# A change to a kernel

A Trainium2 kernel in raw Bass. Each change is traced through the code before it is run; then its result is given, and at the end why.

## The inputs

From the reference program:

~~~python
D_MODEL = 1024
BATCH = 1
SEQ = 256
DEPTH = 2
N_MIXERS = 4
GRID_W = 64
CONV_K = 5
NORM_EPS = 1e-6
GDN_HEADS = 8
GDN_DK = 128
GDN_DV = 128
GDN_CHUNK = 64
GDN_QK = GDN_HEADS * GDN_DK
GDN_V = GDN_HEADS * GDN_DV
GDN_CONV_CH = 2 * GDN_QK + GDN_V
GDN_IN = GDN_CONV_CH + GDN_V + 4 * GDN_HEADS
SSD_INNER = 2 * D_MODEL
SSD_HEADDIM = 64
SSD_HEADS = SSD_INNER // SSD_HEADDIM
SSD_GROUPS = 4
SSD_STATE = 128
SSD_CHUNK = 64
SSD_BC = SSD_GROUPS * SSD_STATE
SSD_CONV_CH = SSD_INNER + 2 * SSD_BC
SSD_IN = SSD_INNER + SSD_CONV_CH + 2 * SSD_HEADS
SWA_HEADS = 16
SWA_KV_HEADS = 4
SWA_HEADDIM = 64
SWA_WINDOW = 128
SWA_IN = (SWA_HEADS + 2 * SWA_KV_HEADS) * SWA_HEADDIM
SWA_OUT = SWA_HEADS * SWA_HEADDIM
ROPE_THETA = 10000.0
NA_HEADS = 16
NA_HEADDIM = 64
NA_ROWS = 8
NA_COLS = 16
NA_WIDTH = NA_HEADS * NA_HEADDIM
NA_IN = 3 * NA_WIDTH
PEER_HEADS = 8
PEER_NKEYS = 128
PEER_EXPERTS = PEER_NKEYS * PEER_NKEYS
PEER_QDIM = 256
PEER_HALF = PEER_QDIM // 2
PEER_TOPK = 16
~~~

The reference program's inputs, by name, type and shape:

~~~text
x: float32 [1, 256, 1024]
norm_mix: float32 [2, 1024]
norm_ffn: float32 [2, 1024]
norm_final: float32 [1024]
gdn_w_in: float32 [1, 1024, 4128]
gdn_conv: float32 [1, 5, 3072]
gdn_a_log: float32 [1, 2, 8]
gdn_dt_bias: float32 [1, 2, 8]
gdn_norm: float32 [1, 128]
gdn_w_out: float32 [1, 1024, 1024]
ssd_w_in: float32 [1, 1024, 5184]
ssd_conv: float32 [1, 5, 3072]
ssd_conv_b: float32 [1, 3072]
ssd_a_log: float32 [1, 2, 32]
ssd_dt_bias: float32 [1, 2, 32]
ssd_d: float32 [1, 32]
ssd_norm: float32 [1, 2048]
ssd_w_out: float32 [1, 2048, 1024]
swa_w_in: float32 [0, 1024, 1536]
swa_sink: float32 [0, 16]
swa_w_out: float32 [0, 1024, 1024]
na_w_in: float32 [0, 1024, 3072]
na_rpb: float32 [0, 16, 15, 31]
na_w_out: float32 [0, 1024, 1024]
peer_w_q: float32 [2, 1024, 2048]
peer_keys: float32 [2, 8, 2, 128, 128]
peer_u: float32 [2, 16384, 1024]
peer_v: float32 [2, 16384, 1024]
~~~

## The kernel

This version passes the check below. Parts that the changes do not touch are left out, as marked.

~~~python
from contextlib import ExitStack
import numpy as np
import concourse.bass as bass
from concourse import mybir
F32 = mybir.dt.float32
F32R = mybir.dt.float32r
F16 = mybir.dt.float16
U32 = mybir.dt.uint32
ALU = mybir.AluOpType
ACT = mybir.ActivationFunctionType
AX = mybir.AxisListType
P = 128
# ... lines 13 to 24 left out
SH = 32
SP_ = 64
SG = 4
SR = SH // SG
SI = SH * SP_
SX = SI // P
SC = SX + 2 * SG
def xbc_tile(m):
    return SX + m if m < 2 * SG else m - 2 * SG
# ... lines 34 to 54 left out
def weight_stream(a):
# ... lines 56 to 67 left out
    for nb in range(SG):
        order += [(("sz", nb, k), a["ssd_z"][nb, k]) for k in range(KD // 2)]
# ... lines 70 to 72 left out
def hybrid_encoder(nc, a, out):
    order, at, tables = weight_stream(a)
    ctx = ExitStack()
    with ctx:
# ... lines 77 to 124 left out
        n_ms, n_root, n_inv, n_new, n_rstd, n_idle = (tiny(NT) for _ in range(6))
# ... lines 126 to 177 left out
        s_wg = take(KD, 2 * SH)
        s_wgs = [flat(p[:, :, :], "s t").rearrange("p (k c) -> p k c", k=KD) for p in p_ag]
        s_lg = take(T)
        s_bias, s_alog, s_nega, s_D = tiny(2 * SH), tiny(2 * SH), tiny(2 * SH), tiny(SH)
        s_dt, s_da, s_ac, s_nac = (tiny(NT, 2 * SH) for _ in range(4))
        over_g = cutter(g_scratch, 512)
        s_z, s_mx, s_ab = (over_g(NT, 2 * SH) for _ in range(3))
        s_ss, s_ms, s_root, s_inv, s_new, s_rstd = (tiny(NT, SG) for _ in range(6))
# ... lines 186 to 189 left out
        s_y = take(NT, SI)
        s_skip = take(NT, SI)
        s_CB = take(SG, NT, 2, P)
# ... lines 193 to 222 left out
        row = [flat(p_ag[0][i * SH:(i + 1) * SH, :, :], "s t") for i in range(2)]
        pick = sb("pick", [P, SH], F32R)[:, :]
        s_row = flat(p_ag[0][:, :, :], "s t")
        mask = flat(p_ag[1][:, :, :], "s t")
        x_loaded, small_loaded, gain_loaded = [sem(f"x{t}_loaded") for t in range(NT)], sem("small_loaded"), sem("gain_loaded")
# ... lines 228 to 231 left out
        hi_ready, lo_ready = sem("hi_ready"), sem("lo_ready")
# ... lines 233 to 242 left out
        SEM = {s: sem(s) for s in (
# ... lines 244 to 247 left out
            "s_cbps s_cb s_bc s_floor s_logdt masked s_zraw s_e s_sum s_m s_yps s_y s_ss s_mean s_root "
# ... lines 249 to 253 left out
        def _(sp):
            for t in range(NT):
                sp.dma_start(x_sb[:, t, :], a["x"][:, t, :]).then_inc(x_loaded[t], 16)
            def load_unit(n):
                if n >= RING:
                    sp.wait_ge(lo_ready, 2 * (n - RING + 1))
                sp.dma_start(ring[:, n % RING, :], order[n][1]).then_inc(landed[n % RING], 16)
            def load_tables(lyr):
                n0 = tables[lyr]
                U, V = a["peer_u"][lyr], a["peer_v"][lyr]
                def one(k, table, i, it=0, tiles=0):
                    sp.wait_ge(lo_ready, it * 8 + 2 * (n0 + k - RING + 1))
# ... lines 266 to 286 left out
        def _(pe):
# ... lines 288 to 293 left out
            def half(n, hf, it=0, step=0):
                pe.wait_ge(lo_ready, it * step + (2 * n + hf + 1))
# ... lines 296 to 521 left out
            def ssd():
                def turn_tok(gi):
                    pe.wait_ge(SEM["s_silued"], 2 * SG + 2 * gi + 2)
# ... lines 525 to 531 left out
                def decay_sums():
                    pe.wait_ge(SEM["s_da"], 1)
                    f, r = slice(0, SH), slice(SH, 2 * SH)
# ... lines 535 to 540 left out
                    mm(PS[7][0:SH, 0:P], s_da[:, 0, f], upper)
                    mm(PS[7][0:SH, P:2 * P], s_da[:, 0, f], ones, True, False)
                    mm(PS[7][0:SH, P:2 * P], s_da[:, 1, f], upper, False, True)
                    mm(PS[7][0:SH, 2 * P:3 * P], s_da[:, 1, r], ones, True, False)
                    mm(PS[7][0:SH, 2 * P:3 * P], s_da[:, 0, r], lower, False, True)
                    mm(PS[7][0:SH, 3 * P:4 * P], s_da[:, 1, r], lower).then_inc(SEM["s_cum"], 1)
                def products_cb(g):
                    pe.wait_ge(SEM["s_silued"], 2 * SG)
                    if g == 1:
                        pe.wait_ge(row_lo, 2)
                    if g >= 2:
                        pe.wait_ge(SEM["s_cb"], g - 1)
                    for st in range(NT):
                        last = mm(PS[6 + g % 2][:, st * T:(st + 1) * T], s_feat[:, SX + g, st * P:(st + 1) * P],
                                  s_feat[:, SX + SG + g, :])
                    last.then_inc(SEM["s_cbps"], 1)
                for m in range(SC):
                    if m >= CONV_BANKS:
                        pe.wait_ge(SEM["s_conved"], m - CONV_BANKS + 1)
                    by_channel(("sx", m), m % CONV_BANKS, None if m else 2)
                    if m == 1:
                        pe.wait_ge(SEM["wg_lo"], 2)
                        gate_logits(s_wgs, 2 * SH).then_inc(SEM["lg_ps"], 1)
                    if m == 2:
                        pe.wait_ge(SEM["lg_sb"], 2)
                        turn_logits(s_lg, 2 * SH).then_inc(SEM["gate_ps"], 1)
                    if m >= 11 and m % 2:
                        turn_tok((m - 11) // 2)
                    if m == 8:
                        decay_sums()
                    if 14 <= m <= 20 and m % 2 == 0:
                        products_cb((m - 14) // 2)
                pe.wait_ge(picks, 6)
                pe.wait_ge(row_lo, 2)
                pe.wait_ge(SEM["s_cumsb"], 1)
                pe.wait_ge(SEM["masked"], 6)
                def spread(h):
                    if h < 2:
                        pe.wait_ge(SEM["s_conved"], SC - 1 + h)
                    else:
                        pe.wait_ge(SEM["s_e"], h - 1)
                    for st in range(NT):
                        o = PS[2 * (h % 2) + st][:, 0:3 * P]
                        mm(o, pick[:, h:h + 1].to_broadcast([P, P]), s_row[:, st * P:(st + 3) * P], True, False)
                        diagonal, masks = (v.rearrange("p (b i) -> p b i", b=3)[:, 0:3:2, :] for v in (o, mask[:, 0:3 * P]))
                        last = mm(diagonal, mask[:, 3 * P:4 * P], masks, False, True)
                    last.then_inc(SEM["s_bc"], 1)
                def y_head(h):
                    q = h // 4
                    if h % 4 == 0 and q >= 2:
                        pe.wait_ge(SEM["s_y"], q - 1)
                    pe.wait_ge(SEM["s_m"], h + 1)
                    x0, x1 = (s_tok[:, t, h * SP_:(h + 1) * SP_] for t in range(NT))
                    for t in range(NT):
                        o = PS[4 + q % 2][:, t * T + h % 4 * SP_:t * T + (h % 4 + 1) * SP_]
                        mm(o, s_M[:, h % 3, 0, t, :], x0, True, False)
                        last = mm(o, s_M[:, h % 3, 1, 1 - t, :], x1, False, True)
                    last.then_inc(SEM["s_yps"], 1)
                def gate_half(h):
                    nb, q, kk = h // SR, h // 2 % (KD // 2), h % 2
                    k = 2 * q + kk
                    if k == 0:
                        pe.wait_ge(SEM["s_zraw" if nb else "s_cb"], 2 * nb if nb else SG)
                    s = half(at[("sz", nb, q)], kk)
                    for t in range(NT):
                        last = part_mm(PS[6 + t][:, :], lambda p: hT[p][:, k, t * P:(t + 1) * P],
                                       lambda p: w_part[p][:, s, :], k == 0, k == KD - 1)
                    last.then_inc(half_used, 1)
                spread(0)
                gate_half(0)
                for h in range(SH):
                    if h % SR:
                        gate_half(h)
                    if h + 1 < SH:
                        spread(h + 1)
                    if h == 0:
                        turn_tok(SX // 2 - 1)
                    if h == 3:
                        pe.wait_ge(SEM["s_toksb"], SX // 2)
                    if h >= 3:
# ... lines 621 to 629 stand in the diff
                        pe.wait_ge(oT_lo, 4 + gi - 3)
                    for kk in range(2):
                        for t in range(NT):
                            k = 2 * gi + kk
# ... lines 634 to 641 stand in the diff
                    if k % 2 == 0:
# ... lines 643 to 648 stand in the diff
                        turn_y(k // 2 + 3)
            def first_queries(lyr):
                def query(m):
                    return PS[4 + m][:, 0:T]
                def by_high_raw(m, hf, kks):
                    s = half(at[("pq", lyr, m)], hf)
                    for kk in kks:
                        k = KD // 2 * hf + kk
                        if m == 0:
                            pe.wait_ge(raw_hi, KD * lyr + k + 1)
                        for p in range(2):
                            mm(query(m), w_part[p][:, s, kk * P:(kk + 1) * P], hT[0][:, k, :], k == 0 and p == 0, False)
                def by_low_raw(m, hf):
                    s = half(at[("pq", lyr, m)], hf)
                    for kk in range(KD // 2):
                        k = KD // 2 * hf + kk
                        pe.wait_ge(raw_lo, KD * lyr + k + 1)
                        last = mm(query(m), w_part[0][:, s, kk * P:(kk + 1) * P], hT[1][:, k, :], False, k == KD - 1)
                    last.then_inc(half_used, 1)
                pe.wait_ge(x_added, 8 * lyr + 2)
                turn_raw(0)
                turn_raw(1)
                by_high_raw(0, 0, (0, 1))
                pe.wait_ge(x_added, 8 * lyr + 4)
                turn_raw(2)
                by_high_raw(0, 0, (2, 3))
                turn_raw(3)
                by_high_raw(0, 1, range(KD // 2))
                by_high_raw(1, 0, range(KD // 2))
                by_low_raw(0, 0)
                by_low_raw(0, 1)
                by_high_raw(1, 1, range(KD // 2))
                by_low_raw(1, 0)
                by_low_raw(1, 1)
            def wide_columns(bank, n, it=0, step=0):
                for hf in range(2):
                    s = half(n, hf, it, step)
                    for kk in range(KD // 2):
                        k = KD // 2 * hf + kk
                        cols = slice(kk * P, (kk + 1) * P)
                        mm(PS[bank][:, :].rearrange("p (e t) -> p e t", e=2), w_part[0][:, s, cols], hT_parts[:, :, k, :], k == 0, False)
                        last = mm(PS[bank][:, 0:T], w_part[1][:, s, cols], hT[0][:, k, :], False, k == KD - 1)
                    last.then_inc(half_used, 1)
            def route(lyr):
                first_queries(lyr)
                for m in range(2, HP):
                    pe.wait_ge(SEM["p_q"], HP * lyr + m - 1)
                    if m == RSTD_AT:
                        pe.wait_ge(rstd_ready, lyr + 1)
                        for t in range(NT):
                            last = mm(PS[6][:, t * P:(t + 1) * P], n_rstd[:, t:t + 1].to_broadcast([P, P]), ident)
                        last.then_inc(rstd_spread, 1)
                    wide_columns(4 + m % 2, at[("pq", lyr, m)])
                pe.wait_ge(SEM["p_q"], HP * (lyr + 1))
                pe.wait_ge(n_scaled, 1 + KD * lyr)
                pe.wait_ge(keys_loaded, 16 * (lyr + 1))
                for g in range(8):
                    t, first_head = g // 2 % 2, 8 * (g // 4) + 4 * (g % 2)
                    if g >= 4:
                        pe.wait_ge(SEM["p_s"], 8 * lyr + g - 3)
                    for e in range(4):
                        hp = first_head + e
                        last = mm(PS[4 + g % 4][:, e * P:(e + 1) * P], p_qT[:, hp, t * P:(t + 1) * P], p_kT[:, hp, :])
                    last.then_inc(SEM["p_sps"], 1)
            def wide_hidden(lyr, i, n, it=0):
                if i >= 4:
                    pe.wait_ge(SEM["p_gelu"], it * 4 + (P * lyr + i - 3))
                wide_columns(i % 4, n, it, 8)
            def hidden(lyr, i, n, it=0, tiles=0):
                if WIDE <= i < WIDE + 2:
                    pe.wait_ge(SEM["p_gelu"], P * lyr + i - 3)
# ... lines 720 to 791 left out
        def _(dve):
# ... lines 793 to 807 left out
            def norm_stats(i):
# ... lines 809 to 813 left out
                link(dve.tensor_tensor(n_inv, n_inv, n_root, ALU.mult))
                link(dve.tensor_tensor(n_new, n_inv, n_root, ALU.mult))
                link(dve.scalar_tensor_tensor(n_rstd, n_new, 3.0, n_inv, ALU.subtract, ALU.mult))
            def norm(i):
                norm_stats(i)
                for b in range(4):
                    for t in range(NT):
                        c = slice(2 * b * P, 2 * (b + 1) * P)
# ... lines 822 to 863 left out
            def rest_of_half(n, hf, it=0, step=0):
                dve.wait_ge(hi_ready, it * step + (2 * n + hf + 1))
                s = (2 * n + hf) % SPLIT
                dve.tensor_tensor(w_part[1][:, s, :], ring[:, n % RING, hf * 512:(hf + 1) * 512],
                                  w_part[0][:, s, :].bitcast(F32), ALU.subtract).then_inc(lo_ready, 1)
# ... lines 869 to 1035 left out
                link(dve.tensor_tensor(new, inv, root, ALU.mult))
                link(dve.tensor_scalar(new, new, -0.5, 1.5, ALU.mult, ALU.add))
                link(dve.tensor_tensor(rstd, new, inv, ALU.mult))
                for b in (0, 2, 1, 3):
                    dve.wait_ge(SEM["g_og"], b + 1)
                    v = g_og[:, 4 * b:4 * b + 4, :]
                    dve.tensor_tensor(v, v, wide(rstd[:, 4 * b:4 * b + 4], P), ALU.mult).then_inc(o_ready, 1)
                for gi in range(4):
                    rest_of_oT(0, gi)
                residual(at[("go", GH - 1)])
            def ssd():
                def gate_input():
                    dve.wait_ge(SEM["gate_ps"], 2)
                    logits = PS[3][:, T:T + 128].rearrange("p (t c) -> p t c", t=NT)
                    link(dve.tensor_tensor(s_z, logits, rows(s_bias, NT), ALU.add))
                    link(dve.tensor_scalar(s_mx, s_z, 0.0, None, ALU.max))
                    dve.scalar_tensor_tensor(s_ab, s_mx, -2.0, s_z, ALU.mult, ALU.add).then_inc(SEM["gateb"], 1)
                def gate_output():
                    dve.wait_ge(SEM["gact"], 2)
                    link(dve.tensor_tensor(s_dt, s_mx, s_ab, ALU.add))
                    dve.scalar_tensor_tensor(s_da, s_dt, -1.0, rows(s_nega, NT), ALU.mult, ALU.mult).then_inc(SEM["s_da"], 1)
                    dve.tensor_scalar(s_z, s_dt, 1.0e-37, None, ALU.max).then_inc(SEM["s_floor"], 1)
                def tok_copy(gi):
                    dve.wait_ge(SEM["s_tokps"], gi + 1)
                    dve.tensor_copy(s_tok[:, :, gi * T:(gi + 1) * T],
                                    PS[4 + gi % 2][:, :].rearrange("p (t w) -> p t w", t=NT)).then_inc(SEM["s_toksb"], 1)
                def cb_copy(g):
                    dve.wait_ge(SEM["s_cbps"], g + 1)
                    v = PS[6 + g % 2][:, :].rearrange("p (q i) -> p q i", i=P)
                    dve.tensor_copy(s_CB[:, g, :, 0, :], v[:, 0:4:3, :])
                    dve.tensor_copy(s_CB[:, g, :, 1, :], v[:, 1:3, :]).then_inc(SEM["s_cb"], 1)
                for m in range(SC):
                    conv(m, s_acc, s_conv, SEM["s_centred"], SEM["s_conved"], xbc_tile(m))
                    if m >= 13 and m % 2:
                        tok_copy((m - 13) // 2)
                    if m >= 16 and m % 2 == 0:
                        cb_copy((m - 16) // 2)
                    if m == 1:
                        dve.wait_ge(SEM["lg_ps"], 2)
                        dve.tensor_copy(s_lg[0:2 * SH, :], PS[3][0:2 * SH, 0:T]).then_inc(SEM["lg_sb"], 1)
                    if m == 2:
                        gate_input()
                    if m == 6:
                        gate_output()
                    if m == 10:
                        dve.wait_ge(SEM["s_cum"], 1)
                        dve.tensor_copy(flat(s_ac, "t c"), PS[3][:, 0:128]).then_inc(SEM["s_cumsb"], 1)
                    if m == 12:
                        make_mask()
                    if m == 14:
                        rest_of_rows(1, SH, s_row[SH:2 * SH, :])
                    if m == 18:
                        dve.wait_ge(SEM["s_logdt"], 1)
                        dve.wait_ge(SEM["s_cumsb"], 1)
                        dve.tensor_tensor(s_nac, s_nac, s_ac, ALU.subtract).then_inc(SEM["s_nac"], 1)
                tok_copy(SX // 2 - 2)
                tok_copy(SX // 2 - 1)
                dve.wait_ge(SEM["s_cb"], SG)
                def weigh(h):
                    dve.wait_ge(SEM["s_sum"], h + 1)
                    if h >= 3:
                        dve.wait_ge(SEM["s_yps"], h - 2)
                    dve.tensor_tensor(s_M[:, h % 3], s_CB[:, h // SR], s_E[:, h % 3, :, 0:2, :], ALU.mult).then_inc(SEM["s_m"], 1)
                def four_out(q):
                    dve.wait_ge(SEM["s_yps"], 4 * (q + 1))
                    dve.wait_ge(SEM["s_skip"], NT * (q // 2 + 1))
                    v = slice(q * T, (q + 1) * T)
                    dve.tensor_tensor(s_y[:, :, v], PS[4 + q % 2][:, :].rearrange("p (t w) -> p t w", t=NT), s_skip[:, :, v],
                                      ALU.add).then_inc(SEM["s_y"], 1)
                def gate_out(g):
                    dve.wait_ge(half_used, 2 * (at[("sz", g, 3)] + 1))
                    for t in range(NT):
# ... lines 1108 to 1121 stand in the diff
                def root_of(gs, nth):
                    dve.wait_ge(SEM["s_root"], nth)
                    polish(*(v[:, :, gs] for v in (s_ms, s_root, s_inv, s_new, s_rstd)))
                def scale_group(g):
                    for t in range(NT):
# ... lines 1127 to 1140 stand in the diff
                    dve.wait_ge(SEM["s_zs"], NT * (SG - 1) + t + 1)
                    dve.tensor_tensor(v, v, s_siluz[:, t, (SG - 1) * 512:], ALU.mult).then_inc(SEM["s_yg"], 1)
                scale_group(1)
                mean_of(late)
                root_of(late, 2)
                rest_of_oT(4, 2)
                rest_of_oT(4, 3)
                scale_group(2)
                scale_group(SG - 1)
                for gi in range(4, SX // 2):
                    rest_of_oT(4, gi)
                residual(at[("so", SX - 1)])
            def top16(rows4, spend, ns):
                def all_four(op):
                    for values, top, idx in rows4:
                        last = op(values, top, idx)
                    return last
                link(all_four(lambda v, top, idx: dve.max(top[:, 0:8], v)))
                spend(ns)
                all_four(lambda v, top, idx: dve.max_index(idx[:, 0:8], top[:, 0:8], v))
                spend(ns + 330)
                link(all_four(lambda v, top, idx: dve.match_replace(v, top[:, 0:8], v, NEG)))
                spend(ns + 330)
                link(all_four(lambda v, top, idx: dve.max(top[:, 8:16], v)))
                spend(ns)
                link(all_four(lambda v, top, idx: dve.max_index(idx[:, 8:16], top[:, 8:16], v)))
                spend(ns + 330)
            def route(lyr):
                lane_in_bank, second_in_bank = PS[6][:, 0:TOPK], PS[6][:, T:2 * T]
                summed, ahead = [0], [TOPK_AHEAD]
                def sum_tile(i):
                    dve.wait_ge(SEM["p_low"], WIDE * lyr + i + 1)
                    v = PS[i % 4][:, 0:T]
                    dve.tensor_tensor(v, v, p_T[:, i % 4, :], ALU.add).then_inc(SEM["p_sum"], 1)
                def spend(ns):
                    ahead[0] -= ns
                    while ahead[0] <= 0 and summed[0] < WIDE:
                        sum_tile(summed[0])
                        summed[0] += 1
                        ahead[0] += TOPK_PER_TILE
                for g in range(8):
                    t, first_head = g // 2 % 2, 8 * (g // 4) + 4 * (g % 2)
                    dve.wait_ge(SEM["p_s"], 8 * lyr + g + 1)
                    top16([(p_s[:, t, hp, :], p_top[:, t, hp, :], p_idx[:, t, hp, :])
                           for hp in range(first_head, first_head + 4)], spend, 1120)
                link(dve.tensor_copy(flat(p_idxf, "t h k"), flat(p_idx, "t h k")))
                halves = p_top.rearrange("p t (h e) k -> p (t h) e k", e=2)
                first = halves[:, :, 0, :].rearrange("p h (k o) -> p h k o", o=1)
                dve.tensor_copy(second_in_bank.rearrange("p (h k) -> p h k", h=NT * PH), halves[:, :, 1, :]).then_inc(SEM["p_ranked"], 1)
                dve.wait_ge(SEM["p_ranked"], lyr + 1)
                second = second_in_bank.rearrange("p (h o k) -> p h o k", h=NT * PH, o=1)
                grid = [P, PH, TOPK, TOPK]
                for t in range(NT):
                    hs = slice(t * PH, (t + 1) * PH)
                    link(dve.tensor_tensor(p_cand[:, hs, :].rearrange("p h (a b) -> p h a b", a=TOPK),
                                           first[:, hs].to_broadcast(grid), second[:, hs].to_broadcast(grid), ALU.add))
                    spend(2700)
                for r0 in range(0, NT * PH, 4):
                    top16([(p_cand[:, r, :], p_best[:, r, :], p_pos[:, r, :]) for r in range(r0, r0 + 4)], spend, 1660)
                dve.tensor_tensor(p_gate, p_best, p_best[:, :, 0:1].to_broadcast([P, NT * PH, TOPK]),
                                  ALU.subtract).then_inc(SEM["p_ex"], 1)
                link(dve.tensor_scalar(p_ab[:, 0], p_pos, 4, None, ALU.logical_shift_right))
                link(dve.tensor_scalar(p_ab[:, 1], p_pos, 15, None, ALU.bitwise_and))
                link(dve.tensor_copy(flat(p_abf, "e h k"), flat(p_ab, "e h k")))
                spend(4200)
                link(dve.tensor_copy(lane_in_bank, const[:, C_IOTA, 0:TOPK]))
                hot = p_hot.rearrange("p h (k a) -> p h k a", a=TOPK)
                idx = p_idxf.rearrange("p t (h e) k -> p (t h) e k", e=2)
                full = [P, 2, TOPK, TOPK]
                lane = lane_in_bank.rearrange("p (o q k) -> p o q k", o=1, q=1)
                def pair_in_bank(h):
                    return PS[(4, 5, 7)[h // 2 % 3]][:, :].rearrange("p (h k a) -> p h k a", h=2, a=TOPK)
                def in_pairs(heads, op):
                    for h in heads:
                        last = op(h, slice(h, h + 2))
# ... lines 1216 to 1292 left out
            def experts(lyr):
# ... lines 1294 to 1312 left out
                dve.wait_ge(lo_ready, 2 * (n1 + 2))
# ... lines 1314 to 1321 left out
            dve.memset(n_root, 1.0).then_inc(root_primed, 1)
# ... lines 1323 to 1341 left out
        def _(act):
# ... lines 1343 to 1355 left out
            def norm_squares(i):
                if not i:
                    act.wait_ge(root_primed, 1)
                act.activation(n_idle, n_root, ACT.Sqrt)
# ... lines 1360 to 1370 left out
                act.activation(n_root, n_ms, ACT.Sqrt).then_inc(n_rooted, 1)
# ... lines 1372 to 1389 left out
            def rows_out(heads):
                copy(row[0][0:heads, :], PS[7][0:heads, :]).then_inc(row_hi, 1)
                copy(pick[0:SH, :], const[0:SH, C_EYE, 0:SH]).then_inc(picks, 1)
                copy(pick[SH:2 * SH, :], const[SH:2 * SH, C_EYE, SH:2 * SH]).then_inc(picks, 1)
                copy(pick[2 * SH:P, :], const[2 * SH:P, C_EYE, 0:SH]).then_inc(picks, 1)
# ... lines 1395 to 1397 left out
            def gdn():
# ... lines 1399 to 1408 left out
                def silu(m):
                    act.wait_ge(SEM["g_conved"], m + 1)
                    act.activation(g_feat[:, m, :], g_acc[:, m % 4, :], ACT.Silu).then_inc(SEM["g_silued"], 1)
                act.wait_ge(small_loaded, 16 * N_SMALL)
                for m in range(GC):
# ... lines 1414 to 1419 left out
                    if m in (1, 2, 4, 6):
                        s = slice((m - 1 if m < 3 else m // 2) * 8, (m if m < 3 else m // 2 + 1) * 8)
# ... lines 1422 to 1442 left out
                act.activation(g_root, g_ms, ACT.Sqrt).then_inc(SEM["g_root"], 1)
# ... lines 1444 to 1478 left out
                        pick_xt(n + 1)
                    x_out(n)
                    if n == GB:
                        z_out(1, 6)
                    if n in (2 * GB, 2 * GB + 1):
                        split(z + n)
                act.wait_ge(SEM["g_zraw"], 2 * NT)
                for t in range(NT):
                    act.activation(g_siluz[:, t, :], g_siluz[:, t, :], ACT.Silu).then_inc(SEM["g_zs"], 1)
                for i, q4 in enumerate(quads):
                    act.wait_ge(SEM["g_S1ps"], i + 1)
                    copy(g_S[:, 4 * q4:4 * q4 + 4, :], PS[4 + q4][:, :].rearrange("p (s d) -> p s d", s=4)).then_inc(SEM["g_S1"], 1)
                for i, q4 in enumerate(quads):
                    d, h0 = q4 // 2, 4 * (q4 % 2)
                    act.wait_ge(SEM["g_RQ"], i + 1)
                    for e in range(4):
                        s = d * GH + h0 + e
                        last = copy(g_inter[:, 4 * q4 + e, :], PS[4 + q4][:, e * P:(e + 1) * P], g_egq[:, 1 - d, s:s + 1])
                    last.then_inc(SEM["g_int"], 1)
                act.activation(n_idle, n_root, ACT.Sqrt)
                for b in range(0, 4, 2):
                    act.wait_ge(SEM["g_O"], b + 1)
                    for s in range(4 * b, 4 * b + 4):
                        last = act.activation(g_sq[:, s, :], g_o[:, s, :], ACT.Square, accum_out=g_ss[:, 0, s:s + 1])
                    last.then_inc(SEM["g_osum"], 1)
                act.wait_ge(SEM["g_omean"], 1)
                act.activation(g_root[:, 0, :], g_ms[:, 0, :], ACT.Sqrt).then_inc(SEM["g_oroot"], 1)
                for b in range(4):
                    act.wait_ge(oT_psum, b + 1)
                    copy(hT[0][:, 2 * b:2 * b + 2, :], PS[b][:, :].rearrange("p (e t) -> p e t", e=2)).then_inc(oT_ready, 1)
                for k in range(GH - 1):
                    split(at[("go", k)] + 2)
            def ssd():
                def silu(m):
                    act.wait_ge(SEM["s_conved"], m + 1)
                    c = xbc_tile(m)
                    act.activation(s_feat[:, c, :], s_acc[:, m % 4, :], ACT.Silu, bias=s_cbias[:, c:c + 1]).then_inc(SEM["s_silued"], 1)
                for m in range(SC):
                    split_half(at[("sx", m)] + 2, 0)
                    act.wait_ge(half_used, 2 * (at[("sx", m)] + 1))
                    c = xbc_tile(m)
                    copy(s_acc[:, m % 4, :], PS[m % CONV_BANKS][:, 0:T], s_conv[:, c, 2:3]).then_inc(SEM["s_centred"], 1)
                    split_half(at[("sx", m)] + 2, 1)
                    if m:
                        silu(m - 1)
                    if m == 3:
                        act.wait_ge(SEM["gateb"], 2)
                        act.activation(s_nega, s_alog, ACT.Exp)
                        act.activation(s_ab, s_ab, ACT.Exp).then_inc(SEM["gexp"], 1)
                    if m == 5:
                        softplus_tail(s_ab, SEM["gexp"], 2).then_inc(SEM["gact"], 1)
                    if m == 13:
                        act.wait_ge(SEM["s_cum"], 1)
                        rows_out(SH)
                    if m == 15:
                        act.wait_ge(SEM["s_floor"], 1)
                        act.activation(s_nac, s_z, ACT.Ln).then_inc(SEM["s_logdt"], 1)
                silu(SC - 1)
                act.activation(n_idle, n_root, ACT.Exp)
                act.wait_ge(SEM["s_nac"], 1)
                def group_gate(g):
                    for t in range(NT):
                        v = s_siluz[:, t, g * 512:(g + 1) * 512]
                        if g < SG - 1:
                            act.wait_ge(SEM["s_zraw"], NT * g + t + 1)
                            act.activation(v, v, ACT.Silu).then_inc(SEM["s_zs"], 1)
                        else:
                            act.wait_ge(half_used, 2 * (at[("sz", g, 3)] + 1))
                            act.activation(v, PS[6 + t][:, :], ACT.Silu).then_inc(SEM["s_zs"], 1)
                def group_squares(g):
                    for t in range(NT):
                        act.wait_ge(SEM["s_yg"], 2 * g + t + 1)
# ... lines 1551 to 1556 stand in the diff
                        act.wait_ge(SEM["s_m"], h - 2)
                    e, b0, b1 = s_E[:, h % 3], PS[2 * (h % 2)], PS[2 * (h % 2) + 1]
                    act.activation(flat(e[:, 0, 0:2, :], "s i"), b0[:, 0:2 * P], ACT.Exp, bias=s_nac[:, 0, h:h + 1])
                    act.activation(e[:, 0, 2, :], b0[:, 2 * P:3 * P], ACT.Exp, bias=s_nac[:, 0, SH + h:SH + h + 1])
                    act.activation(e[:, 1, 0, :], b1[:, 0:P], ACT.Exp, bias=s_nac[:, 1, h:h + 1])
# ... lines 1562 to 1587 stand in the diff
                    if k == 1:
                        y_out(2)
                        y_out(3)
                    elif k % 2 and k // 2 + 3 < SX // 2:
                        y_out(k // 2 + 3)
            def route(lyr):
                for m in range(HP):
                    split_half(at[("pq", lyr, m)] + 2, 0)
                    act.wait_ge(half_used, 2 * (at[("pq", lyr, m)] + 1))
                    if m < 2:
                        copy(p_qT[:, m, :], PS[4 + m][:, 0:T]).then_inc(SEM["p_q"], 1)
                    else:
                        copy(p_qT[:, m, :], PS[4 + m % 2][:, T:2 * T]).then_inc(SEM["p_qlow"], 1)
                    split_half(at[("pq", lyr, m)] + 2, 1)
                act.wait_ge(n_scaled, KD * (lyr + 1))
                for b in range(KD // 2):
                    copy(flat(hT[0][:, 2 * b:2 * b + 2, :], "k t"), PS[b][:, :]).then_inc(scaled_hi, 1)
                act.wait_ge(rstd_ready, lyr + 1)
                for g in range(8):
                    t, first_head = g // 2 % 2, 8 * (g // 4) + 4 * (g % 2)
                    act.wait_ge(SEM["p_sps"], 8 * lyr + g + 1)
                    copy(p_s[:, t, first_head:first_head + 4, :], PS[4 + g % 4][:, :].rearrange("p (e k) -> p e k", e=4),
                         n_rstd[:, t:t + 1]).then_inc(SEM["p_s"], 1)
            def experts(lyr):
                n0 = tables[lyr]
                n1 = n0 + P
                def early(i):
                    split_half(n0 + i + 2, 0)
                    act.wait_ge(half_used, 2 * (n0 + i + 1))
                    act.activation(p_map[:, i, :], PS[i % 2][:, 0:T], ACT.Gelu).then_inc(SEM["p_gelu"], 1)
                    split_half(n0 + i + 2, 1)
                def late(i, it=0):
                    split_half(n0 + i + 2, 0, it, 8)
                    act.wait_ge(half_used, it * 8 + 2 * (n0 + i + 1))
                    act.activation(PS[i % 2][:, 0:T], PS[i % 2][:, 0:T], ACT.Gelu).then_inc(SEM["p_gelu"], 1)
                    split_half(n0 + i + 2, 1, it, 8)
                def row_of(i, it):
                    return flat(p_map[:, bass.ds(it * 4 + i, 1), :], "i t") if not isinstance(it, int) else p_map[:, i, :]
                def wide_gelu(i, it=0):
                    act.wait_ge(SEM["p_sum"], it * 4 + (WIDE * lyr + i + 1))
                    act.activation(row_of(i, it), PS[i % 4][:, 0:T], ACT.Gelu).then_inc(SEM["p_gelu"], 1)
                def wide(i, it=0):
                    split_half(n0 + i + 2, 0, it, 8)
                    act.wait_ge(half_used, it * 8 + 2 * (n0 + i + 1))
                    copy(p_T[:, i % 4, :], PS[i % 4][:, T:2 * T]).then_inc(SEM["p_low"], 1)
                    split_half(n0 + i + 2, 1, it, 8)
                    if i >= 2:
                        wide_gelu(i - 2, it)
                def row_of_ones(i, it):
                    return copy(row_of(EARLY + i, it).rearrange("p (c j) -> p c j", j=P),
                                const[:, C_ONE:C_ONE + 1, :].to_broadcast([P, 2, P]))
                for i in range(4):
                    wide(i)
                with act.Fori(0, FIRST_ONE // 4 - 1) as it:
                    for i in range(4, 8):
                        wide(i, it)
                with act.Fori(0, (SECOND_ONE - FIRST_ONE) // 4) as it:
                    for i in range(4):
                        wide(FIRST_ONE + i, it)
                        row_of_ones(i, it)
                act.wait_ge(SEM["p_ranked"], lyr + 1)
                with act.Fori(0, (LAST_ONE - SECOND_ONE) // 4) as it:
                    for i in range(4):
                        wide(SECOND_ONE + i, it)
                        row_of_ones(SECOND_ONE - FIRST_ONE + i, it).then_inc(SEM["p_ones"], 1)
                for i in range(LAST_ONE, WIDE):
                    wide(i)
                for i in range(WIDE - 2, WIDE):
                    wide_gelu(i)
                for i in range(WIDE, EXP_AT):
                    early(i)
                act.wait_ge(SEM["p_ex"], lyr + 1)
                act.activation(p_gate, p_gate, ACT.Exp).then_inc(SEM["p_exd"], 1)
                for i in range(EXP_AT, EARLY):
                    early(i)
                def weighed_row(it, q, first=False):
                    if not first or q >= 2:
                        act.wait_ge(SEM["p_mapps"], it * 16 + (T * lyr + 4 * q - 4))
                    nth = bass.ds(it * 4 + q, 1)
                    high, low = (p_A[:, 4 * (q % 2) + 3, e, :] for e in range(2))
                    act.activation(high, iota, ACT.Abs, bias=p_minus_key[:, nth]).then_inc(SEM["p_dist"], 1)
                    act.wait_ge(SEM["p_dist"], it * 8 + (T // 2 * lyr + 2 * q + 1))
                    act.activation(high, high, ACT.Relu, bias=p_T[:, 2, bass.ds(it * 16 + (4 * q + 3), 1)],
                                   scale=p_minus[:, nth]).then_inc(SEM["p_dist"], 1)
                    act.wait_ge(SEM["p_dist"], it * 8 + (T // 2 * lyr + 2 * q + 2))
                    copy(low, high, p_ratio[:, nth]).then_inc(SEM["p_hotS"], 1)
                def hidden_and_rows(it, first=False, last=False):
                    for q in (0, 2):
                        for i in (EARLY + 1 + q, EARLY + 2 + q):
                            if isinstance(it, int):
                                late(4 * it + i)
                            else:
                                late(i, it)
# ... lines 1681 to 1685 left out
                late(EARLY)
# ... lines 1687 to 1691 left out
                for i in range(EARLY + 1 + T // 4, P):
                    late(i)
# ... lines 1694 to 1712 left out
        def _(pool):
# ... lines 1714 to 1726 left out
            def rest_of_unit(n, it=0, step=0):
                for hf in range(2):
                    pool.wait_ge(hi_ready, it * step + (2 * n + hf + 1))
                    s = (2 * n + hf) % SPLIT
                    pool.tensor_tensor(w_part[1][:, s, :], ring[:, n % RING, hf * 512:(hf + 1) * 512],
                                       w_part[0][:, s, :].bitcast(F32), ALU.subtract).then_inc(lo_ready, 1)
# ... lines 1733 to 1743 left out
            def split_gates(wg, parts, hi, lo, nth):
                pool.tensor_copy(parts[0], wg).then_inc(hi, 1)
                pool.wait_ge(hi, nth)
# ... lines 1747 to 1750 left out
            for b in range(GB):
                pool.wait_ge(SEM["g_Ah"], 2 * (b + 1))
                s = slice(4 * b, 4 * b + 4)
# ... lines 1754 to 1777 left out
            pool.wait_ge(lo_ready, 2 * at[("sx", 0)])
# ... lines 1779 to 1784 left out
            rest_of_units(at[("sx", 2)], at[("sz", 0, 2)])
            pool.wait_ge(SEM["s_silued"], SC)
            pool.dma_start(s_gain, a["ssd_norm"].partition_broadcast(P)).then_inc(gain_loaded, 16)
            def skip(g):
                pool.wait_ge(SEM["s_toksb"], 2 * g + 2)
                for t in range(NT):
                    v = slice(g * 512, (g + 1) * 512)
                    pool.tensor_tensor(s_skip[:, t, v].rearrange("p (h d) -> p h d", h=SR),
                                       s_tok[:, t, v].rearrange("p (h d) -> p h d", h=SR),
                                       wide(s_D[:, g * SR:(g + 1) * SR], SP_), ALU.mult).then_inc(SEM["s_skip"], 1)
            for h in range(SH):
                pool.wait_ge(SEM["s_e"], h + 1)
                e = s_E[:, h % 3]
                pool.tensor_tensor(e[:, :, 0, :], e[:, :, 0, :], e[:, :, 2, :], ALU.add).then_inc(SEM["s_sum"], 1)
                if h % SR == 1:
                    skip(h // SR)
                if h > SR and h % SR == 5:
                    g = h // SR - 1
                    pool.wait_ge(SEM["s_y"], 2 * (g + 1))
                    for t in range(NT):
                        pool.wait_ge(SEM["s_zs"], 2 * g + t + 1)
                        v = s_y[:, t, g * 512:(g + 1) * 512]
                        pool.tensor_tensor(v, v, s_siluz[:, t, g * 512:(g + 1) * 512], ALU.mult).then_inc(SEM["s_yg"], 1)
            pool.wait_ge(lo_ready, 2 * at[("so", 2)])
# ... lines 1809 to 1857 left out
~~~

## The check

Each version is built for the chip and then run in the instruction-level simulator with its race detector on. The run must end, and the outputs must be finite and agree with the reference within bounds. A version can fail by a data race, a semaphore race, a deadlock, NaN or inf, wrong values, a read of memory that it has not written, or a refusal by the build. The simulator fills memory that was never written with NaN and refuses most reads of bytes that still belong to an earlier tile.

## Change 1, to the kernel above

~~~diff
--- before.py
+++ after.py
@@ -621,9 +621,6 @@
                         y_head(h - 3)
                     if h and h % SR == 0:
                         gate_half(h)
-                y_head(SH - 3)
-                y_head(SH - 2)
-                y_head(SH - 1)
                 def turn_y(gi):
                     pe.wait_ge(o_ready, 4 + NT * (gi // 2 + 1))
                     if gi >= 4:
@@ -634,8 +631,12 @@
                             last = pe.transpose(PS[gi % 4][:, (2 * kk + t) * P:(2 * kk + t + 1) * P],
                                                 s_y[:, t, k * P:(k + 1) * P], ident)
                     last.then_inc(oT_psum, 1)
+                y_head(SH - 3)
+                y_head(SH - 2)
+                pe.wait_ge(SEM["s_e"], SH - 1)
                 turn_y(0)
                 turn_y(1)
+                y_head(SH - 1)
                 pe.wait_ge(SEM["s_y"], 2 * SG)
                 pe.wait_ge(SEM["s_zs"], NT * SG)
                 for k in range(SX):
@@ -643,6 +644,7 @@
                         pe.wait_ge(oT_lo, 4 + k // 2 + 1)
                     out_row("so", k, SX)
                     if k == 1:
+                        pe.wait_ge(SEM["s_e"], SH)
                         turn_y(2)
                         turn_y(3)
                     elif k % 2 and k // 2 + 3 < SX // 2:
@@ -1108,14 +1110,6 @@
                         dve.tensor_copy(s_siluz[:, t, g * 512:(g + 1) * 512], PS[6 + t][:, :]).then_inc(SEM["s_zraw"], 1)
                 def gate_rest(h):
                     rest_of_half(at[("sz", 0, 0)] + h // 2 + 2, h % 2)
-                dve.wait_ge(lo_ready, 2 * at[("sz", 0, 2)])
-                for h in range(SH):
-                    gate_rest(h)
-                    if h % SR == SR - 1 and h < SH - 1:
-                        gate_out(h // SR)
-                    weigh(h)
-                    if h >= 6 and h % 4 == 3:
-                        four_out(h // 4 - 1)
                 def mean_of(gs):
                     dve.wait_ge(SEM["s_ss"], NT * gs.stop)
                     dve.tensor_scalar(s_ms[:, :, gs], s_ss[:, :, gs], 1.0 / 512, EPS, ALU.mult, ALU.add).then_inc(SEM["s_mean"], 1)
@@ -1127,14 +1121,25 @@
                         v = s_y[:, t, g * 512:(g + 1) * 512]
                         dve.scalar_tensor_tensor(v, v, s_rstd[:, t, g:g + 1], s_gain[:, g * 512:(g + 1) * 512],
                                                  ALU.mult, ALU.mult).then_inc(o_ready, 1)
-                early, late = slice(0, SG - 1), slice(SG - 1, SG)
-                mean_of(early)
-                root_of(early, 1)
-                dve.wait_ge(gain_loaded, 16)
-                scale_group(0)
-                four_out(2 * SG - 1)
+                early, late = slice(0, SG // 2), slice(SG // 2, SG)
+                dve.wait_ge(lo_ready, 2 * at[("sz", 0, 2)])
+                for h in range(SH):
+                    gate_rest(h)
+                    if h % SR == SR - 1 and h < SH - 1:
+                        gate_out(h // SR)
+                    weigh(h)
+                    if h >= 6 and h % 4 == 3:
+                        four_out(h // 4 - 1)
+                    if h == SH - 8:
+                        mean_of(early)
+                    if h == SH - 5:
+                        root_of(early, 1)
+                        dve.wait_ge(gain_loaded, 16)
+                    if h == SH - 4:
+                        scale_group(0)
                 rest_of_oT(4, 0)
                 rest_of_oT(4, 1)
+                four_out(2 * SG - 1)
                 for t in range(NT):
                     v = s_y[:, t, (SG - 1) * 512:]
                     dve.wait_ge(SEM["s_y"], 2 * SG)
@@ -1551,6 +1556,9 @@
                         act.activation(s_junk, s_y[:, t, g * 512:(g + 1) * 512], ACT.Square,
                                        accum_out=s_ss[:, t, g:g + 1]).then_inc(SEM["s_ss"], 1)
                         act.wait_ge(SEM["s_ss"], 2 * g + t + 1)
+                def roots(gs, nth):
+                    act.wait_ge(SEM["s_mean"], nth)
+                    act.activation(s_root[:, :, gs], s_ms[:, :, gs], ACT.Sqrt).then_inc(SEM["s_root"], 1)
                 for h in range(SH):
                     act.wait_ge(SEM["s_bc"], h + 1)
                     if h >= 3:
@@ -1562,26 +1570,24 @@
                     act.activation(flat(e[:, 1, 1:3, :], "s i"), b1[:, P:3 * P], ACT.Exp, bias=s_nac[:, 1, SH + h:SH + h + 1]
                                    ).then_inc(SEM["s_e"], 1)
                     if h == SH - 1:
-                        act.activation(n_idle, n_root, ACT.Sqrt)
+                        act.activation(n_idle, n_root, ACT.Silu)
                     split_half(at[("sz", 0, 0)] + h // 2 + 2, h % 2)
                     if h > SR and h % SR == 2:
                         group_gate(h // SR - 1)
+                    if h == SH - 6:
+                        roots(slice(0, SG // 2), 1)
                     if h > SR and h % SR == 7:
                         group_squares(h // SR - 1)
-                def roots(gs, nth):
-                    act.wait_ge(SEM["s_mean"], nth)
-                    act.activation(s_root[:, :, gs], s_ms[:, :, gs], ACT.Sqrt).then_inc(SEM["s_root"], 1)
-                roots(slice(0, SG - 1), 1)
-                group_gate(SG - 1)
                 def y_out(gi):
                     act.wait_ge(oT_psum, 4 + gi + 1)
                     b = gi % 4
                     copy(hT[0][:, 2 * b:2 * b + 2, :], PS[b][:, :].rearrange("p (e t) -> p e t", e=2)).then_inc(oT_ready, 1)
+                group_gate(SG - 1)
                 y_out(0)
                 y_out(1)
                 act.activation(n_idle, n_root, ACT.Sqrt)
                 group_squares(SG - 1)
-                roots(slice(SG - 1, SG), 2)
+                roots(slice(SG // 2, SG), 2)
                 for k in range(SX):
                     if k < SX - 1:
                         split(at[("so", k)] + 2)
~~~

### Trace

1. Hunks, in order.
- PE: the three trailing `y_head` calls leave the end of the head loop.
- PE: `y_head(29)` and `y_head(30)` come first, then a wait on `s_e` at 31, `turn_y(0)` and `turn_y(1)` (banks 0 and 1), then `y_head(31)` (bank 5).
- PE: at `k == 1` a wait on `s_e` at 32 precedes `turn_y(2)` and `turn_y(3)` (banks 2 and 3).
- DVE: the head loop moves below the helpers. `early` becomes groups 0:2 and `late` 2:4. `mean_of(early)` runs at h=24, `root_of` and the gain wait at h=27, `scale_group(0)` at h=28. `four_out(7)` follows `rest_of_oT(4, 1)`.
- ACT: `roots` is defined earlier and called at h=26. The dummy at h=31 becomes Silu. `group_gate(3)` no longer follows roots. The last roots call covers 2:4.

2. Constants: SH=32, SR=8, SG=4, SX=16. SEQ 256 over P gives NT=2. Head spreads use `PS[2 * (h % 2) + st]`: even heads take banks 0 and 1, odd heads 2 and 3.

3. Are banks 0 and 1 free for `turn_y(0)` and `turn_y(1)`? Their last spread is h=30. ACT reads them in the Exp calls of h=30, and the last of those carries the `s_e` increment to 31. The ACT queue is strict FIFO by the Trainium skill's PSUM page, and the increment is attached to the last reader. PE now waits for `SH - 1` = 31. ACT may still be reading banks 2 and 3 for h=31, which are other banks. `y_head(31)` writes bank 4 + 7%2 = 5. No bank conflict here.

4. Are banks 2 and 3 free for `turn_y(2)` and `turn_y(3)`? Their last spread is h=31. The removed order reached this through `y_head(31)` and `s_m`; now there is also an explicit `pe.wait_ge(SEM["s_e"], SH)`, which is 32. Closed.

5. Mean at DVE h=24 waits for `s_ss` at NT*2 = 4. ACT runs squares at h=15 (group 0), 23 (group 1) and 31 (group 2), so 4 is reached at ACT h=23. Those squares need `s_yg` 3 and 4, from Pool h=21. Pool needs `s_y` 4: `four_out` runs at h=7, 11, 15, 19 for q=0..3, so DVE h=19 supplies it. Pool also needs `s_zs` 4, from ACT h=18. Nothing there depends on DVE h=24.

6. Roots at ACT h=26 wait for `s_mean` 1, from DVE h=24. Does DVE h=24 need ACT h=26? `gate_rest(24)` needs the split made in ACT iteration 24. `weigh(24)` needs `s_sum` 25 (Pool after `s_e` 25) and `s_yps` 22, which is `y_head(21)` at PE h=24. Before that head, PE issues `spread(25)`, which needs `s_e` 24. No return edge. In the same ACT iteration `group_gate(2)` needs `s_zraw` 6, from `gate_out(2)` at DVE h=23.

7. `root_of` at DVE h=27 waits for `s_root` 1, from ACT h=26. ACT reaches it once `split_half` finishes, which waits on gate halves that PE issues in its own loop. The body of `split_half` is left out, but its place within iteration 26 is unchanged. DVE's `four_out(5)` at h=27 needs `s_yps` 24 (PE h=26) and `s_skip` 6 (Pool h=17). The gain DMA is issued by Pool before its head loop, so waiting for 16 at h=27 closes.

8. `scale_group(0)` at h=28 overwrites `s_y` columns 0:512. Could an old reader remain? Pool's product for group 0 was seen by ACT through `s_yg`, and ACT's square of group 0 was counted in `s_ss` before the DVE wait of 4. Later `four_out` calls touch columns from q*256 with q=6 or more. The rstd of group 0 is written by `polish` over 0:2, whose body is left out; its operands are just the 0:2 slices.

9. Can PE block at `turn_y(0)` for ever? It needs `o_ready` 4 + 2*(0+1) = 6: four from the earlier mixer and two from `scale_group(0)`. DVE h=28 needs `s_yps` 26, from PE h=28. Then `weigh(31)` needs `s_yps` 29, from `y_head(28)` at PE h=31. `y_head(29)` and `y_head(30)` need `s_m` 30 and 31, and neither comes after a turn. So PE reaches `turn_y(0)` and gets its 6.

10. Tail on DVE: after h=31, `four_out(6)` needs `s_yps` 28. `rest_of_oT(4, 0)` and `(4, 1)` depend on `y_out(0)` and `y_out(1)`, which need `oT_psum` 5 and 6. On ACT, `group_gate(3)` precedes them and waits on `half_used` for `gate_half(31)`, issued inside the PE loop. ACT h=31 also squares group 2, needing `s_yg` 6 from Pool h=29, which needs `s_y` 6 from DVE h=27 and `s_zs` 6 from ACT h=26. All precede.

11. Had `four_out(7)` stayed before the rests it would have needed `s_yps` 32; after them, `y_head(31)` is issued once both turns pass. It needs `s_m` 32, already issued by `weigh(31)`. DVE then multiplies group 3 after `s_y` 8 and `s_zs` 7 and 8, bringing `s_yg` to 8. ACT's `group_squares(3)` takes `s_yg` 7 and 8 after the two y_outs. No ring.

12. Late half: `scale_group(1)` uses the rstd of group 1, which lies in the early slice 0:2, and lifts `o_ready` to 8 for `turn_y(2)`. `mean_of(late)` waits for `s_ss` 8, roots on ACT cover `slice(2, 4)` after `s_mean` 2, and `root_of(late, 2)` waits for `s_root` 2 before `scale_group(2)` and `scale_group(3)`. Each group gets mean, root and scale exactly once.

13. Does the split at 2 leave group 2 stale? Group 2's square is at ACT h=31, after the early mean, but `early.stop` is 2, so the early pass never reads it. The slices are [P, 2, 2] on small SBUF tiles, legal for DVE and ACT. Late writes to `s_root` follow the early polish through `s_mean` 2.

14. `y_out(0)` now may write `hT[0]` before `y_head(31)`. Last readers of `hT` in this phase are the gate halves, through h=31; the turns come after them in PE order, matmuls complete in program order, and ACT waits on `oT_psum`. `hT[1]` is written only after `oT_ready`. Heads read `s_M` and `s_tok`.

15. `group_gate(3)` can also run earlier than before, filling the last 512 columns of `s_siluz`. The allocation of `s_siluz` is in left-out lines, so an alias cannot be examined. It reads banks 6 and 7 after `half_used`; PE's out rows still follow `s_zs` 8 and `s_y` 8, which free banks 4 to 7.

16. The dummy Silu reads `n_root`, already initialised, and writes only `n_idle`. Table switches are placed by the build, so Sqrt at h=26 followed by Exp gives right values.

17. Forecast: a pass. The riskiest new access is the transpose into banks 0 and 1 while the last head is still in flight, closed by `pe.wait_ge(SEM["s_e"], SH - 1)`. The in-loop scale of group 0 is closed by the `s_ss` wait of 4. The residual risk lies in unseen buffer aliasing.

Verdict before the run: it passes the check (chance of passing: 88 in 100).

### Result

The version passed the check. It also gave the right result on a Trainium2 chip.

## Why change 1 passed

A near version failed with a data race:

~~~text
PsumBankConflict: PSUM bank conflict (core 0): PE WRITE(bank5) and the earlier DVE READ(bank5) both use PSUM bank 5, partitions 0-31, and nothing orders them: the earlier instruction is DVE instruction #1855 and engine PE is only synchronized with DVE instructions through #1853.
Prior Instruction I-9302 : DVE TensorTensor wait:S[s_skip]>=8 out=[dt.float32@arena_set+16128:[[32768, 128], [2048, 2], [1, 256]]] in=[dt.float32@bank5_set:[[512, 128], [1, 512]], dt.float32@arena_set+20224:[[32768, 128], [2048, 2], [1, 256]]] op=AluOpType.add  update:S[s_y]++1
[cut]
~~~

From that version to this one:

~~~diff
--- before.py
+++ after.py
@@ -638,5 +638,5 @@
                 turn_y(1)
                 y_head(SH - 1)
-                pe.wait_ge(SEM["s_y"], 2 * SG - 1)
+                pe.wait_ge(SEM["s_y"], 2 * SG)
                 pe.wait_ge(SEM["s_zs"], NT * SG)
                 for k in range(SX):
@@ -1583,7 +1583,7 @@
                     b = gi % 4
                     copy(hT[0][:, 2 * b:2 * b + 2, :], PS[b][:, :].rearrange("p (e t) -> p e t", e=2)).then_inc(oT_ready, 1)
+                group_gate(SG - 1)
                 y_out(0)
                 y_out(1)
-                group_gate(SG - 1)
                 act.activation(n_idle, n_root, ACT.Sqrt)
                 group_squares(SG - 1)
~~~

The easiest place to break is PSUM bank 5. `y_head(SH - 1)` writes `PS[4 + q % 2]` with q = 7, and `four_out(2 * SG - 1)` reads that bank on DVE.

In the earlier kernel that read came before `rest_of_oT(4, 0)`, so PE's wait on `oT_lo` (4 + 0 + 1 = 5) would by DVE order also have covered it. The change moves the read after `rest_of_oT(4, 1)`. Now only `pe.wait_ge(SEM["s_y"], 2 * SG)`, a wait for 8, orders it before the output rows. The eighth `s_y` increment belongs to `four_out(7)` itself.

The near version waited for `2 * SG - 1` = 7, which `four_out(6)` already meets. Its message names a DVE add waiting for `s_skip` 8 and updating `s_y`, reading bank5. NT * (7 // 2 + 1) = 8, and bank5 means odd q, so #1855 is `four_out(7)`. PE was synchronized only through #1853, likely `rest_of_oT(4, 0)`.

The conflicting PE write is likely an `out_row("so", 0, SX)` matmul; its body is left out. The rule comes from the message and from the Trainium skill's PSUM page: two engines must be kept apart by bank and quadrant.

Banks 0 and 1 are freed by `s_e` 31, and 2 and 3 by `s_e` 32. No wait ring forms in the tail.

The trace in hindsight. The forecast was right. Step 15 decided it: output rows follow `s_y` 8 and `s_zs` 8. It gives this one clause and misses that moving `four_out(7)` behind the rests leaves `s_y` 8 as the only guard of bank 5. Step 17 ranks banks 0 and 1 as riskiest, while the near run shows bank 5.

Step 10 is false in "after h=31, `four_out(6)`": it runs inside iteration h=31, after `weigh(31)`, since 31 // 4 - 1 = 6.

Steps 7, 8, 14 and 15 rested partly on the left-out bodies of `split_half`, `polish`, `rest_of_oT` and `out_row` and on the unseen place of `s_siluz`. The simulator's pass settles for that model the doubts about aliasing and about a hang; the chip run gave the right result separately.

To carry over. When a PSUM evacuation is moved later on its engine past an instruction whose semaphore another engine awaits, check that the next writer of the bank waits, directly or through other engines' waits, for the evacuation's own increment, counted to its last value, or for the increment of a later compute instruction or drain on the evacuating engine.
